# A change to a kernel

A Trainium2 kernel in Tile. Each change is traced through the code before it is run; then its result is given, and at the end why.

## The inputs

From the reference program:

~~~python
D_MODEL = 1024
BATCH = 1
SEQ = 256
DEPTH = 2
CHUNK = 64
WINDOW = 128
WIN_CHUNKS = WINDOW // CHUNK
BAND = (WIN_CHUNKS + 1) * CHUNK
HEAD_DIM = 64
ATTN_WIDTH = D_MODEL // 2
N_Q_HEADS = ATTN_WIDTH // HEAD_DIM
N_KV_HEADS = N_Q_HEADS // 4
KV_WIDTH = N_KV_HEADS * HEAD_DIM
LRU_WIDTH = D_MODEL
LRU_BLOCKS = 16
LRU_BLOCK = LRU_WIDTH // LRU_BLOCKS
CONV_WIDTH = 4
LRU_C = 8.0
N_MEM = 256
MEM_HEADS = 4
MEM_WIDTH = D_MODEL // 2
MEM_HEAD_DIM = MEM_WIDTH // MEM_HEADS
N_BRANCH = 3
D_FF = 11 * D_MODEL // 4
EPS = 1e-6
IN_WIDTH = ATTN_WIDTH + 2 * KV_WIDTH + 2 * LRU_WIDTH + MEM_WIDTH + N_BRANCH * D_MODEL
kernel_name = 'hybrid_swa_rglru_memory_macaron'
~~~

The reference program's inputs, by name, type and shape:

~~~text
x: float32 [1, 256, 1024]
mem: float32 [1, 256, 1024]
ffn1_norm: float32 [2, 1024]
ffn1_w_gate: float32 [2, 1024, 2816]
ffn1_w_up: float32 [2, 1024, 2816]
ffn1_w_down: float32 [2, 2816, 1024]
mix_norm: float32 [2, 1024]
w_in: float32 [2, 1024, 6400]
gate_bias: float32 [2, 3072]
attn_sinks: float32 [2, 8]
w_attn_out: float32 [2, 512, 1024]
conv_w: float32 [2, 4, 1024]
conv_b: float32 [2, 1024]
lru_wa: float32 [2, 16, 64, 64]
lru_ba: float32 [2, 1024]
lru_wx: float32 [2, 16, 64, 64]
lru_bx: float32 [2, 1024]
lru_lambda: float32 [2, 1024]
w_lru_out: float32 [2, 1024, 1024]
mem_norm: float32 [2, 1024]
w_mem_kv: float32 [2, 1024, 1024]
w_mem_out: float32 [2, 512, 1024]
w_out: float32 [2, 1024, 1024]
ffn2_norm: float32 [2, 1024]
ffn2_w_gate: float32 [2, 1024, 2816]
ffn2_w_up: float32 [2, 1024, 2816]
ffn2_w_down: float32 [2, 2816, 1024]
final_norm: float32 [1024]
~~~

## The kernel

This version passes the check below. Parts that the changes do not touch are left out, as marked.

~~~python
import numpy as np
import concourse.bass as bass
import concourse.bacc as bacc
import concourse.tile as tile
from concourse import mybir
from concourse.bass_utils import run_bass_kernel_spmd
F32 = mybir.dt.float32
F32R = mybir.dt.float32r
I32 = mybir.dt.int32
AF = mybir.ActivationFunctionType
ALU = mybir.AluOpType
AX = mybir.AxisListType
D = 1024
S = 256
DEPTH = 2
KT = D // 128
D_FF = 2816
FT = D_FF // 128
N_MEM = 256
NQ = 8
HB = 8
EPS = 1e-6
BIG = 1e30
NBLK = 2 * 1728
NSLAB = NBLK // HB
WIN_SCALE = 0.125
MEM_SCALE = 128.0 ** -0.5
AHEAD = 3
LOAD_AHEAD = 4
C_Q, C_K, C_V, C_XR, C_YR, C_CQ, C_G = 0, 512, 640, 768, 1792, 2816, 3328
VEC8 = ("ffn1_norm", "mix_norm", "ffn2_norm", "mem_norm", "conv_b", "lru_ba", "lru_bx", "lru_lambda")
def vec_layout():
    off, n = {}, 0
    for l in range(DEPTH):
        for v in VEC8:
            off[v, l] = n
            n += 8
        off["gate_bias", l] = n
        n += 24
        off["conv_w", l] = n
        n += 32
        off["attn_sinks", l] = n
        n += 8
    off["final_norm", 0] = n
    n += 8
    return off, n
VOFF, NVEC = vec_layout()
def cols(c):
    return slice(c, c + 128)
class Halves:
    def __init__(self, t, nm, n=KT):
        self.slots = [t.big(nm, F32R, (128, 4, 2, 256)) for _ in range((n + 3) // 4)]
    def both(self, k):
        return self.slots[k // 4][:, k % 4, :, :].rearrange("p a n -> p (a n)")
    def hi(self, k, n=1):
        return self.part(k, n, 0)
    def lo(self, k, n=1):
        return self.part(k, n, 1)
    def part(self, k, n, i):
        s = self.slots[k // 4]
        return s[:, k % 4, i, :] if n == 1 else s[:, k % 4:k % 4 + n, i, :]
class Trunk:
    def __init__(self, tc, xT, memT, wpack, pk, const, outT):
        self.tc, self.nc = tc, tc.nc
        self.xT, self.memT, self.wpack, self.pkd, self.constd, self.outT = xT, memT, wpack, pk, const, outT
        self.order = []
        self.prepped = 0
        self.wtiles = {}
        self.dmaed = 0
        self.relief = 0
        self.stages = {}
        self.now = 0
        self.tasks = []
        self.uid = 0
    def name(self, s):
        self.uid += 1
        return f"{s}_{self.uid}"
    def pools(self, ctx):
        tc = self.tc
        e = ctx.enter_context
        self.pc = e(tc.tile_pool(name="const", bufs=1))
        self.pbig = e(tc.tile_pool(name="big", bufs=14))
        self.ph4 = e(tc.tile_pool(name="h4", bufs=3))
        self.ps2 = e(tc.tile_pool(name="s2", bufs=6))
        self.ps1 = e(tc.tile_pool(name="s1", bufs=3))
        self.psm = e(tc.tile_pool(name="sm", bufs=2))
        self.pst = e(tc.tile_pool(name="stage", bufs=4))
        self.phl = e(tc.tile_pool(name="hl", bufs=5))
        self.pmm = e(tc.tile_pool(name="mm", bufs=3, space=bass.MemoryType.PSUM))
        self.patt = e(tc.tile_pool(name="att", bufs=2, space=bass.MemoryType.PSUM))
    def big(self, nm, dt=F32, shape=(128, 8, 256)):
        return self.pbig.tile(list(shape), dt, tag="big", name=self.name(nm))
    def h4(self, nm, dt=F32, shape=(128, 4, 256)):
        return self.ph4.tile(list(shape), dt, tag="h4", name=self.name(nm))
    def s2(self, nm, dt=F32, shape=(128, 2, 256)):
        return self.ps2.tile(list(shape), dt, tag="s2", name=self.name(nm))
    def s1(self, nm, dt=F32, shape=(128, 256)):
        return self.ps1.tile(list(shape), dt, tag="s1", name=self.name(nm))
    def sm(self, nm, shape=(128, 4)):
        return self.psm.tile(list(shape), F32, tag="sm_" + nm, name=self.name(nm))
    def mm(self, nm):
        return self.pmm.tile([128, 2, 2, 256], F32, tag="mm", name=self.name(nm))
    def att(self, nm):
        return self.patt.tile([128, 512], F32, tag="att", name=self.name(nm))
    def vec(self, v, l, i=None, n=8):
        o = VOFF[v, l]
        return self.pk[:, o:o + n] if i is None else self.pk[:, o + i:o + i + 1]
    def at(self, delay, fn, *a):
        self.uid += 1
        self.tasks.append((self.now + delay, self.uid, lambda: fn(*a)))
    def tick(self):
        self.now += 1
        while True:
            due = sorted(t for t in self.tasks if t[0] <= self.now)
            if not due:
                return
            self.tasks.remove(due[0])
            due[0][2]()
    def flush(self):
        self.now -= 1
        self.tick()
    def load(self, n=1):
        s = self.dmaed
        self.dmaed += 1
        st = self.pst.tile([128, HB * 128], F32, tag="stage", name=f"st_{s}")
        self.stages[s] = st
        for i in range(n):
            c = slice(i * HB * 128 // n, (i + 1) * HB * 128 // n)
            self.nc.sync.dma_start(st[:, c], self.wpack[s][:, c])
            yield
    def prep(self, n=1):
# ... lines 132 to 136 left out
        st = self.stages.pop(s)
        hi = self.phl.tile([128, HB * 128], F32R, tag="hi", name=f"whi_{s}")
        lo = self.phl.tile([128, HB * 128], F32R, tag="lo", name=f"wlo_{s}")
# ... lines 140 to 142 left out
        for i in range(n):
# ... lines 144 to 146 left out
            eng.tensor_tensor(lo[:, c], st[:, c], hi[:, c].bitcast(F32), op=ALU.subtract)
            yield
    def block(self, w, l, rows, cls, n=1):
        i = len(self.order)
        s, j = divmod(i, HB)
        if j == 0:
            while self.prepped <= min(s + AHEAD, NSLAB - 1):
                list(self.prep())
            self.tick()
        for m in range(n):
            self.order.append((w, l, rows, slice(cls.start + 128 * m, cls.start + 128 * m + 128) if n > 1 else cls))
        hi, lo = self.wtiles[s]
        c = slice(j * 128, (j + n) * 128)
        return hi[:, c], lo[:, c]
    def gemm(self, out, blocks, X, ks=None):
        n = len(blocks)
        both = out.rearrange("p a n -> p (a n)")
        for k in range(n) if ks is None else ks:
            hi, lo = self.block(*blocks[k])
            mm = self.nc.tensor.matmul
            mm(both, hi, X.both(k), start=(k == 0), stop=False)
            mm(out[:, 0, :], lo, X.hi(k), start=False, stop=(k == n - 1))
    def pair(self, nm, mk, X):
        ps = self.mm(nm)
        for m in range(2):
            self.gemm(ps[:, m, :, :], mk(m), X)
        return ps
    def singles(self, nm, mk, X):
        self.relief = 2
        for m in range(2):
            ps = self.mm(nm)
            self.gemm(ps[:, 0, :, :], mk(m), X)
            yield m, ps[:, 0:1, :, :]
    def two_pairs(self, nm, mk0, mk1, X):
        ps = [self.mm(nm) for _ in range(2)]
        for ks in (range(0, KT - 2), range(KT - 2, KT)):
            for p, mk in zip(ps, (mk0, mk1)):
                self.gemm(p[:, 0, :, :], mk(0), X, ks)
        for p, mk in zip(ps, (mk0, mk1)):
            self.gemm(p[:, 1, :, :], mk(1), X)
        return ps
    def join(self, dst, ps, then=None, late=False):
        self.nc.scalar.copy(dst, ps[:, :, 1, :])
        def add():
            self.nc.vector.tensor_tensor(dst, ps[:, :, 0, :], dst, op=ALU.add)
            if then:
                then()
        add() if late else self.at(1, add)
    def split(self, src, X, k, n, delay=None):
        hi = lambda: self.nc.scalar.activation(X.hi(k, n), src, AF.Copy)
        lo = lambda: self.nc.vector.tensor_tensor(X.lo(k, n), src, X.hi(k, n).bitcast(F32), op=ALU.subtract)
        if delay is None:
            hi()
            lo()
        else:
            self.at(delay, hi)
            self.at(delay + 1, lo)
    def rstd_a(self, parts, root=False):
        nc = self.nc
        ps = self.att("stat")
        for t in range(2):
            for i, a in enumerate(parts):
                nc.tensor.matmul(ps[:, t:t + 1], a[:, 128 * t:128 * t + 128], self.ones[:, 0:1],
                                 start=(i == 0), stop=(i == len(parts) - 1))
        r, v, t = (self.sm(s, (128, 2)) for s in ("r", "v", "t"))
        V = nc.vector
        V.tensor_scalar(v, ps[:, 0:2], 1.0 / D, EPS, op0=ALU.mult, op1=ALU.add)
        if root:
            nc.scalar.activation(t, v, AF.Sqrt)
            V.reciprocal(r, t)
        else:
            V.tensor_scalar(t.bitcast(I32), v.bitcast(I32), 1, None, op0=ALU.logical_shift_right)
            V.tensor_scalar(r.bitcast(I32), t.bitcast(I32), -1, 0x5F3759DF, op0=ALU.mult, op1=ALU.add)
        for _ in range(1 if root else 3):
            V.tensor_tensor(t, r, r, op=ALU.mult)
            V.scalar_tensor_tensor(t, t, -0.5, v, op0=ALU.mult, op1=ALU.mult)
            V.scalar_tensor_tensor(r, t, 1.5, r, op0=ALU.add, op1=ALU.mult)
        dg = self.s1("dg")
        for t in range(2):
            V.tensor_scalar(dg[:, 128 * t:128 * t + 128], self.ident, r[:, t:t + 1], None, op0=ALU.mult)
        return dg
    def rstd_b(self, dg, R):
        ps = self.att("rst")
        self.nc.tensor.matmul(ps[:, 0:256], self.ones, dg, start=True, stop=True)
        self.nc.vector.tensor_copy(R, ps[:, 0:256])
    class Norm:
        def __init__(self, t, vname, l, split=True):
            self.t, self.acc, self.R, self.v, self.l, self.waiting = t, None, None, vname, l, []
            self.xs, self.sq = None, []
            if split:
                self.xs = Halves(t, "xs")
        def hi_tiles(self, x, k0, n):
            for k in range(k0, k0 + n):
                self.t.nc.scalar.activation(self.xs.hi(k), x[:, k, :], AF.Copy, scale=self.t.vec(self.v, self.l, k))
        def lo_tiles(self, x, k0, n):
            for k in range(k0, k0 + n):
                self.t.nc.vector.scalar_tensor_tensor(
                    self.xs.lo(k), x[:, k, :], self.t.vec(self.v, self.l, k), self.xs.hi(k).bitcast(F32),
                    op0=ALU.mult, op1=ALU.subtract)
        def square(self, x, p):
            t = self.t
            if self.acc is None:
                self.acc = t.ps2.tile([128, 2, 256], F32, tag="acc", name=t.name("acc"), bufs=1)
                sq = self.acc
            else:
                sq = t.s2("sq")
            self.sq.append(sq)
            t.nc.scalar.activation(sq, x[:, 2 * p:2 * p + 2, :], AF.Square)
        def add(self):
            sq = self.sq.pop(0)
            if sq is not self.acc:
                self.t.nc.vector.tensor_tensor(self.acc, self.acc, sq, op=ALU.add)
        def on_pair(self, x, p):
            t = self.t
            if self.xs is not None:
                t.at(1, self.hi_tiles, x, 2 * p, 2)
                t.at(1 if p == 2 else 2, self.lo_tiles, x, 2 * p, 2)
            t.at(1, self.square, x, p)
            t.at(3, self.add)
        def on_last(self, x, k):
            self.hi_tiles(x, k, 1)
            self.lo_tiles(x, k, 1)
            if k == KT - 1:
                self.t.at(1, self.square, x, 3)
                self.t.at(2, self.add)
        def then(self, a, b):
            self.t.at(a, self.a)
            self.t.at(b, self.b)
        def a(self):
            self.dg = self.t.rstd_a([self.acc[:, 0, :], self.acc[:, 1, :]])
        def b(self):
            self.R = self.t.ps1.tile([128, 256], F32, tag="R", name=self.t.name("R"), bufs=2)
            self.t.rstd_b(self.dg, self.R)
            self.R2 = self.R.unsqueeze(1).to_broadcast([128, 2, 256])
            for f in self.waiting:
                f()
        def when(self, f):
            if self.R is None:
                self.waiting.append(f)
            else:
                f()
    def start(self):
# ... lines 289 to 292 left out
        self.pk = self.pc.tile([128, NVEC], F32, name="pk")
        nc.scalar.dma_start(self.pk, self.pkd)
        self.x = self.big("x")
        n0 = self.Norm(self, "ffn1_norm", 0)
        ld = lambda p: nc.sync.dma_start(self.x[:, 2 * p:2 * p + 2, :], self.xT[:, 2 * p:2 * p + 2, :])
        self.cst = self.pc.tile([128, 640], F32, name="cst")
        self.ones, self.ident, self.dist = self.cst[:, 0:128], self.cst[:, 128:256], self.cst[:, 256:640]
        w0, w1 = self.load(2), self.load(2)
        for step in ((ld, 0), (next, w0), (ld, 1), (next, w0), (ld, 2), (next, w1), (next, w1), (ld, 3)):
            step[0](step[1])
        nc.sync.dma_start(self.cst, self.constd)
        def split(p):
            for k, eng in ((2 * p, nc.scalar), (2 * p + 1, nc.vector)):
                hi = n0.xs.hi(k)
                g = self.vec(n0.v, 0, k)
                if k % 2:
                    nc.vector.tensor_scalar(hi, self.x[:, k, :], g, None, op0=ALU.mult)
                else:
                    nc.scalar.activation(hi, self.x[:, k, :], AF.Copy, scale=g)
            n0.lo_tiles(self.x, 2 * p, 2)
        w0, w1 = self.prep(4), self.prep(4)
        for f, a in ((split, 0), (next, w0), (next, w0), (split, 1), (next, w0), (next, w0), (split, 2),
                     (next, w1), (next, w1), (next, w1), (next, w1), (split, 3)):
            f(a)
        for p in range(4):
            self.at(1 + p // 2, n0.square, self.x, p)
            self.at(2 + p // 2, n0.add)
        n0.then(6, 8)
        return n0
    def lru_consts(self):
        nc, V = self.nc, self.nc.vector
        lc = self.pc.tile([128, 10, 8 * DEPTH], F32, name="lc")
        col = iter(range(10))
        t = lambda nm: lc[:, next(col), :]
        y, ab, z, s, s2, w, acc = (t(f"lc{i}") for i in range(7))
        self.cv, self.cvn, self.cv2 = t("cv"), t("cvn"), t("cv2")
        for l in range(DEPTH):
            V.tensor_scalar(y[:, 8 * l:8 * l + 8], self.vec("lru_lambda", l), -1.0, None, op0=ALU.mult)
        N = 9
        def step1():
            V.scalar_tensor_tensor(ab, y, -1.0, y, op0=ALU.mult, op1=ALU.max)
            nc.scalar.activation(z, ab, AF.Exp, scale=-1.0)
        def step2():
            V.tensor_scalar(s, z, 2.0, None, op0=ALU.add)
            V.reciprocal(w, s)
            V.tensor_tensor(s, z, w, op=ALU.mult)
            V.tensor_tensor(s2, s, s, op=ALU.mult)
            V.tensor_scalar(acc, s2, 1.0 / (2 * N + 1), 1.0 / (2 * N - 1), op0=ALU.mult, op1=ALU.add)
        def series(ks):
            for k in ks:
                V.tensor_tensor(acc, acc, s2, op=ALU.mult)
                V.tensor_scalar(acc, acc, 1.0 / (2 * k + 1), None, op0=ALU.add)
        def step3():
            V.tensor_tensor(acc, acc, s, op=ALU.mult)
            V.tensor_scalar(y, y, 0.0, None, op0=ALU.max)
            V.scalar_tensor_tensor(acc, acc, 2.0, y, op0=ALU.mult, op1=ALU.add)
            V.tensor_scalar(self.cv, acc, -8.0, None, op0=ALU.mult)
            V.tensor_scalar(self.cvn, acc, 8.0, None, op0=ALU.mult)
            V.tensor_scalar(self.cv2, acc, -16.0, None, op0=ALU.mult)
        step1()
        self.at(1, step2)
        self.at(3, series, range(N - 2, N - 5, -1))
        self.at(5, series, range(N - 5, N - 8, -1))
        self.at(7, series, range(N - 8, -1, -1))
        self.at(9, step3)
    def load_mem(self):
        self.mem = self.big("mem")
        self.nc.sync.dma_start(self.mem, self.memT)
    def mem_norm(self):
        n = self.Norm(self, "mem_norm", 0, split=False)
        self.load_mem()
        for p in range(4):
            self.at(5 + p, n.square, self.mem, p)
            self.at(6 + p, n.add)
        def b():
            self.Rm = self.pc.tile([128, 256], F32, name="Rm")
            self.rstd_b(n.dg, self.Rm)
        self.at(11, n.a)
        self.at(14, b)
    def mem_split(self, l):
        m = self.mem
        n = self.Norm(self, "mem_norm", l)
        for p in range(4):
            mp = m[:, 2 * p:2 * p + 2, :]
            R2 = self.Rm.unsqueeze(1).to_broadcast([128, 2, 256])
            self.at(2 * p, lambda mp=mp: self.nc.gpsimd.tensor_tensor(mp, mp, R2, op=ALU.mult))
            self.at(2 * p + 3, n.hi_tiles, m, 2 * p, 2)
            self.at(2 * p + 4, n.lo_tiles, m, 2 * p, 2)
        self.mn = n.xs
    def ffn(self, l, w, norm, nxt, last=False):
        nc, V = self.nc, self.nc.vector
        h = Halves(self, "h", FT)
        kb = lambda nm, fp: (lambda m: [(f"{w}_{nm}", l, cols(128 * k), cols(128 * (2 * fp + m))) for k in range(KT)])
        def gate(pg):
            g = self.s2("g")
            def rest():
                V.tensor_tensor(g, g, norm.R2, op=ALU.mult)
                self.at(1, lambda: nc.scalar.activation(g, g, AF.Silu))
            self.join(g, pg, lambda: norm.when(rest))
            return g
        def up(pu, g, fp):
            u = self.s2("u")
            if fp == FT // 2 - 1:
                self.join(u, pu, late=True)
                V.tensor_tensor(u, u, norm.R2, op=ALU.mult)
                V.tensor_tensor(u, u, g, op=ALU.mult)
                self.at(1, self.split, u, h, 2 * fp, 2)
                return
            def rest():
                nc.gpsimd.tensor_tensor(u, u, norm.R2, op=ALU.mult)
                self.at(2, lambda: V.tensor_tensor(u, u, g, op=ALU.mult))
                self.split(u, h, 2 * fp, 2, delay=3)
            self.join(u, pu, lambda: norm.when(rest))
        for fp in range(FT // 2):
            if fp == 0:
                pg, pu = self.two_pairs("pgu", kb("w_gate", fp), kb("w_up", fp), norm.xs)
                g = gate(pg)
            else:
                g = gate(self.pair("pg", kb("w_gate", fp), norm.xs))
                pu = self.pair("pu", kb("w_up", fp), norm.xs)
            up(pu, g, fp)
        n = self.Norm(self, *nxt)
        down = lambda mp: (lambda m: [(f"{w}_w_down", l, cols(128 * f), cols(128 * (2 * mp + m))) for f in range(FT)])
        if last:
            return self.finish(n, down, h)
        for mp in range(3):
            self.half_step(self.x[:, 2 * mp:2 * mp + 2, :], self.pair("pd", down(mp), h))
            n.on_pair(self.x, mp)
        for m, ps in self.singles("pd", down(3), h):
            self.half_step(self.x[:, 6 + m:7 + m, :], ps)
            n.on_last(self.x, 6 + m)
        return n
    def half_step(self, xp, ps):
        for i in range(2):
            self.nc.vector.scalar_tensor_tensor(xp, ps[:, :, i, :], 0.5, xp, op0=ALU.mult, op1=ALU.add)
    def finish(self, n, down, h):
        nc, V, A, G = self.nc, self.nc.vector, self.nc.scalar, self.nc.gpsimd
        x = self.x
        g = lambda k: self.vec("final_norm", 0, k)
        xg = self.big("xg")
        def gain(p):
            for k in (2 * p, 2 * p + 1):
                A.activation(xg[:, k, :], x[:, k, :], AF.Copy, scale=g(k))
        for mp in range(3):
            self.half_step(x[:, 2 * mp:2 * mp + 2, :], self.pair("pd", down(mp), h))
            n.on_pair(x, mp)
            self.at(1, gain, mp)
        warm = self.sm("warm")
        A.activation(warm, self.ident[:, 0:4], AF.Sqrt)
        sq = self.s2("sq")
        for m, ps in self.singles("pd", down(3), h):
            k = 6 + m
            self.half_step(x[:, k:k + 1, :], ps)
            V.tensor_tensor(sq[:, m, :], x[:, k, :], x[:, k, :], op=ALU.mult)
            A.activation(xg[:, k, :], x[:, k, :], AF.Copy, scale=g(k))
        while self.tasks:
            self.tick()
        dg = self.rstd_a([n.acc[:, 0, :], n.acc[:, 1, :], sq[:, 0, :], sq[:, 1, :]], root=True)
        R = self.att("rst")[:, 0:256]
        nc.tensor.matmul(R, self.ones, dg, start=True, stop=True)
        for p in range(4):
            s = slice(2 * p, 2 * p + 2)
            V.tensor_tensor(xg[:, s, :], xg[:, s, :], R.unsqueeze(1).to_broadcast([128, 2, 256]), op=ALU.mult)
            (nc.sync, nc.scalar)[p % 2].dma_start(self.outT[:, s, :], xg[:, s, :])
    def mem_kv(self, l):
        nc = self.nc
        assert len(self.order) % 4 == 0
        self.mkv = self.big("mkv")
        kT = self.mkv[:, 0:4, :]
        v = self.mkv[:, 4:8, :].rearrange("p (t a) n -> p t (a n)", t=2)
        for p in range(2):
            ps = self.pair("mk", lambda m: [("w_mem_kv", l, cols(128 * k), cols(128 * (2 * p + m)))
                                            for k in range(KT)], self.mn)
            self.join(kT[:, 2 * p:2 * p + 2, :], ps)
        ps = self.mm("mv").rearrange("p t a n -> p t (a n)")
        for k in range(KT):
            hi, lo = self.block("w_mem_kv", l, cols(128 * k), cols(512), n=4)
            for t in range(2):
                xh, xl = (a[:, 128 * t:128 * t + 128] for a in (self.mn.hi(k), self.mn.lo(k)))
                nc.tensor.matmul(ps[:, t, :], xh, hi, start=(k == 0), stop=False)
                nc.tensor.matmul(ps[:, t, :], xh, lo, start=False, stop=False)
                nc.tensor.matmul(ps[:, t, :], xl, hi, start=False, stop=(k == KT - 1))
        for t in range(2):
            nc.scalar.copy(v[:, t, :], ps[:, t, :])
        self.mk, self.mv = kT, v
    def mix(self, l, norm, nxt):
        nc, V, A, G = self.nc, self.nc.vector, self.nc.scalar, self.nc.gpsimd
        w = lambda base, p: (lambda m: [("w_in", l, cols(128 * k), cols(base + 128 * (2 * p + m))) for k in range(KT)])
        sl = lambda p: slice(2 * p, 2 * p + 2)
        xr, xc = self.big("xr"), self.big("xc")
        xcs = Halves(self, "xcs")
        def project(dst, ps, eng=G):
            mult = lambda: eng.tensor_tensor(dst, dst, norm.R2, op=ALU.mult)
            self.join(dst, ps, lambda: norm.when(mult))
# ... lines 487 to 490 left out
            def first():
                for c in (2 * p, 2 * p + 1):
                    A.activation(xc[:, c, :], xr[:, c, :], AF.Identity, scale=tap(c, 3), bias=self.vec("conv_b", l, c))
            def others(c):
                for d in (1, 2, 3):
                    V.scalar_tensor_tensor(xc[:, c, d:], xr[:, c, :256 - d], tap(c, 3 - d), xc[:, c, d:],
                                           op0=ALU.mult, op1=ALU.add)
# ... lines 498 to 519 left out
        kv = self.ps2.tile([128, 2, 256], F32, tag="kv", name=self.name("kv"), bufs=1)
        ps = self.pair("pkv", w(C_K, 0), norm.xs)
        project(kv, ps, V)
        vt = self.ps1.tile([128, 2, 128], F32, tag="vt", name=self.name("vt"), bufs=1)
        def v_transpose():
            ps = self.att("pvt")
            for t in range(2):
                nc.tensor.transpose(ps[:, 128 * t:128 * t + 128], kv[:, 1, 128 * t:128 * t + 128], self.ident)
            A.copy(vt.rearrange("p a n -> p (a n)"), ps[:, 0:256])
        self.at(4, v_transpose)
        qcq = self.big("qcq")
# ... lines 531 to 538 left out
        def decay(c):
            cv = lambda t: t[:, 8 * l + c:8 * l + c + 1]
            e2, nth = self.s1("e2"), self.s1("nth")
            A.activation(e2, r[:, c, :], AF.Exp, scale=cv(self.cv2))
            A.activation(nth, r[:, c, :], AF.Tanh, scale=cv(self.cvn))
            A.activation(a[:, c, :], r[:, c, :], AF.Exp, scale=cv(self.cv))
            V.scalar_tensor_tensor(ms[:, c, :], e2, 1.0, nth, op0=ALU.add, op1=ALU.mult)
            G.tensor_scalar(ms[:, c, :], ms[:, c, :], 0.0, None, op0=ALU.max)
# ... lines 547 to 550 left out
        T_LRU = 21
        yr = self.big("yr")
        hv = lambda q: slice(4 * q, 4 * q + 4)
        def root(q):
            h = hv(q)
            A.activation(ms[:, h, :], ms[:, h, :], AF.Sqrt)
        def drive(q):
            h = hv(q)
            V.memset(ms[:, h, 0:1], 1.0)
            V.tensor_tensor(ms[:, h, :], ms[:, h, :], gi[:, h, :], op=ALU.mult)
        def scan(c):
            V.tensor_tensor_scan(gi[:, c, :], a[:, c, :], ms[:, c, :], 0.0, op0=ALU.mult, op1=ALU.add)
        def gelu(q):
            A.activation(yr[:, hv(q), :], yr[:, hv(q), :], AF.Gelu_apprx_tanh)
        def gated(q):
            h = hv(q)
            if q == 0:
                out["R"] = Halves(self, "R")
            V.tensor_tensor(yr[:, h, :], yr[:, h, :], gi[:, h, :], op=ALU.mult)
            self.split(yr[:, h, :], out["R"], 4 * q, 4, delay=1)
# ... lines 571 to 578 left out
        for p in range(4):
            ps = self.pair("pyr", w(C_YR, p), norm.xs)
            project(yr[:, sl(p), :], ps)
        gates = []
        def sig(g, p):
            for c in (2 * p, 2 * p + 1):
                A.activation(gates[g][:, c, :], gates[g][:, c, :], AF.Sigmoid, bias=self.vec("gate_bias", l, 8 * g + c))
# ... lines 586 to 588 left out
        for g in range(3):
            gt = self.big(f"g{g}")
            gates.append(gt)
            for p in range(4):
                ps = self.pair("pgt", w(C_G + 1024 * g, p), norm.xs)
                project(gt[:, sl(p), :], ps)
                if g == 2:
                    self.at(3, sig, g, p)
        xm = Halves(self, "m")
        while any(k not in out for k in "ACR"):
            self.tick()
        for p in range(4):
            acc = None
            for nm, gt, X, n in (("w_attn_out", gates[0], out["A"], 4), ("w_mem_out", gates[2], out["C"], 4),
                                 ("w_lru_out", gates[1], out["R"], KT)):
                rows = (lambda k: ("q", k)) if nm == "w_attn_out" else (lambda k: cols(128 * k))
                mk = lambda m: [(nm, l, rows(k), cols(128 * (2 * p + m))) for k in range(n)]
                t = self.s2("gated")
                if p == 3 and gt is gates[1]:
                    for m, ps in self.singles("pbr", mk, X):
                        tm, one = t[:, m:m + 1, :], slice(6 + m, 7 + m)
                        self.join(tm, ps, late=True)
                        V.tensor_tensor(tm, tm, gt[:, one, :], op=ALU.mult)
                        V.tensor_tensor(tm, tm, acc[:, m:m + 1, :], op=ALU.add)
                        self.split(tm[:, 0, :], xm, 6 + m, 1)
                    continue
                def gated(t=t, gt=gt, acc=acc, p=p):
                    eng = V if gt is gates[1] or p == 3 else G
                    eng.tensor_tensor(t, t, gt[:, sl(p), :], op=ALU.mult)
                    if acc is not None:
                        eng.tensor_tensor(t, t, acc, op=ALU.add)
                self.join(t, self.pair("pbr", mk, X), gated)
                acc = t
            if p < 3:
                self.split(acc, xm, 2 * p, 2, delay=2)
        n = self.Norm(self, *nxt)
        wo = lambda p: (lambda m: [("w_out", l, cols(128 * k), cols(128 * (2 * p + m))) for k in range(KT)])
        def add(k, n_, ps):
            xp = self.x[:, k:k + n_, :]
            for i in range(2):
                V.tensor_tensor(xp, ps[:, :, i, :], xp, op=ALU.add)
        for p, ps in enumerate(self.two_pairs("pwo", wo(0), wo(1), xm)):
            add(2 * p, 2, ps)
            n.on_pair(self.x, p)
        add(4, 2, self.pair("pwo", wo(2), xm))
        n.on_pair(self.x, 2)
        for m, ps in self.singles("pwo", wo(3), xm):
            add(6 + m, 1, ps)
            n.on_last(self.x, 6 + m)
        return n
    def attention_tasks(self, l, kv, vt, qcq, out):
        nc, V, A, T, G = self.nc, self.nc.vector, self.nc.scalar, self.nc.tensor, self.nc.gpsimd
        k = kv[:, 0, :]
        sinks = self.vec("attn_sinks", l)
        st = {}
        def win_scores(qt, g):
            n = 128 * (qt + 1)
            qs = slice(128 * qt, 128 * qt + 128)
            gp = slice(64 * g, 64 * g + 64)
            P = self.h4("P")
            d = self.dist[:, 0:128] if qt == 0 else self.dist[:, 128:384]
            for i in range(qt + 1):
                ps = self.att("ws").rearrange("p (a n) -> p a n", n=n)
                js = range(4) if qt == 0 else range(2 * i, 2 * i + 2)
                for j in js:
                    T.matmul(ps[:, j - js[0], :], qcq[gp, j, qs], k[gp, 0:n], start=True, stop=True)
                for j in js:
                    V.scalar_tensor_tensor(P[:, j, 0:n], d, -8.0 * 2.0 ** -(4 * g + j + 1), ps[:, j - js[0], :],
                                           op0=ALU.mult, op1=ALU.add)
            mx, ng, es, den = (self.sm(s) for s in ("mx", "ng", "es", "den"))
            sk = sinks[:, 4 * g:4 * g + 4]
            V.tensor_reduce(mx, P[:, :, 0:n], axis=AX.X, op=ALU.max)
            V.scalar_tensor_tensor(mx, mx, WIN_SCALE, sk, op0=ALU.mult, op1=ALU.max)
            V.tensor_scalar(ng, mx, -1.0, None, op0=ALU.mult)
            V.tensor_tensor(es, sk, mx, op=ALU.subtract)
            st["w", qt, g] = (P, ng, es, den)
        def win_exp(qt, g):
            n = 128 * (qt + 1)
            P, ng, es, den = st["w", qt, g]
            for j in range(4):
                A.activation(P[:, j, 0:n], P[:, j, 0:n], AF.Exp, scale=WIN_SCALE, bias=ng[:, j:j + 1],
                             accum_out=den[:, j:j + 1])
            A.activation(es, es, AF.Exp)
        def diagonals(den):
            V.reciprocal(den, den)
            dg = self.s2("dgh", F32, (128, 4, 128))
            V.tensor_tensor(dg, self.ident.unsqueeze(1).to_broadcast([128, 4, 128]),
                            den.unsqueeze(2).to_broadcast([128, 4, 128]), op=ALU.mult)
            return dg
        def win_norm(qt, g):
            P, ng, es, den = st["w", qt, g]
            V.tensor_tensor(den, den, es, op=ALU.add)
            st["w", qt, g] = (P, diagonals(den))
        def win_transpose(qt, g):
            P, dg = st.pop(("w", qt, g))
            if "P0" not in st:
                st["P0"] = self.big("PT0", F32, (128, 2, 4, 256))
                st["P1"] = self.h4("PT1", F32, (128, 2, 4, 128))
            for t in range(qt + 1):
                ps = self.att("wt").rearrange("p (a n) -> p a n", n=128)
                for j in range(4):
                    T.matmul(ps[:, j, :], P[:, j, 128 * t:128 * t + 128], dg[:, j, :], start=True, stop=True)
                A.copy(st["P0"][:, g, :, 128 * qt:128 * qt + 128] if t == 0 else st["P1"][:, g, :, :], ps)
        def win_values():
            out["A"] = Halves(self, "A", 4)
            ps = self.mm("wv").rearrange("p a b n -> p (a b) n")
            for j in range(4):
                for t in range(2):
                    for g in range(2):
                        gp = slice(64 * g, 64 * g + 64)
                        if t == 0:
                            T.matmul(ps[gp, j, :], vt[:, 0, gp], st["P0"][:, g, j, :], start=True, stop=False)
                        else:
                            T.matmul(ps[gp, j, 128:256], vt[:, 1, gp], st["P1"][:, g, j, :], start=False, stop=True)
            self.split(ps, out["A"], 0, 4, delay=0)
        def mem_scores(qt):
            qs = slice(128 * qt, 128 * qt + 128)
            ng, den = self.sm("ng"), self.sm("den")
            tiles = []
            for i in range(2):
                ps = self.att("ms").rearrange("p (a n) -> p a n", n=256)
                tiles.append(ps)
                for h in range(2):
                    T.matmul(ps[:, h, :], qcq[:, 4 + 2 * i + h, qs], self.mk[:, 2 * i + h, :], start=True, stop=True)
                V.tensor_reduce(ng[:, 2 * i:2 * i + 2], ps, axis=AX.X, op=ALU.max)
            V.tensor_scalar(ng, ng, -MEM_SCALE, None, op0=ALU.mult)
            st["m", qt] = (tiles, ng, den)
        def mem_exp(qt):
            tiles, ng, den = st["m", qt]
            P = self.h4("P")
            for h in range(4):
                A.activation(P[:, h, :], tiles[h // 2][:, h % 2, :], AF.Exp, scale=MEM_SCALE, bias=ng[:, h:h + 1],
                             accum_out=den[:, h:h + 1])
            st["m", qt] = (P, den)
        def mem_norm(qt):
            P, den = st["m", qt]
            st["m", qt] = (P, diagonals(den))
        def mem_transpose(qt):
            P, dg = st.pop(("m", qt))
            if "M" not in st:
                st["M"] = self.big("MT", F32, (128, 4, 2, 256))
            for t in range(2):
                ps = self.att("mt").rearrange("p (a n) -> p a n", n=128)
                for h in range(4):
                    T.matmul(ps[:, h, :], P[:, h, 128 * t:128 * t + 128], dg[:, h, :], start=True, stop=True)
                A.copy(st["M"][:, :, t, 128 * qt:128 * qt + 128], ps)
        def mem_values():
            out["C"] = Halves(self, "C", 4)
            ps = self.mm("mv").rearrange("p a b n -> p (a b) n")
            for h in range(4):
                for t in range(2):
                    T.matmul(ps[:, h, :], self.mv[:, t, 128 * h:128 * h + 128], st["M"][:, h, t, :],
                             start=(t == 0), stop=(t == 1))
            self.split(ps, out["C"], 0, 4, delay=0)
        for (qt, g), ts in (((0, 0), (1, 3, 4, 7)), ((0, 1), (3, 5, 6, 9)), ((1, 0), (10, 12, 13, 15)),
                            ((1, 1), (13, 15, 16, 18))):
            for t, f in zip(ts, (win_scores, win_exp, win_norm, win_transpose)):
                self.at(t, f, qt, g)
        for qt, ts in enumerate(((16, 17, 19, 22), (19, 20, 22, 24))):
            for t, f in zip(ts, (mem_scores, mem_exp, mem_norm, mem_transpose)):
                self.at(t, f, qt)
        self.at(20, win_values)
        self.at(26, mem_values)
    def run(self):
        nc = self.nc
        n = self.start()
        for l in range(DEPTH):
            if l == 0:
                self.at(10, self.mem_norm)
                self.at(26, self.mem_split, 0)
                self.at(32, self.lru_consts)
            else:
                self.at(10, self.load_mem)
                self.at(14, self.mem_split, 1)
            n = self.ffn(l, "ffn1", n, ("mix_norm", l))
            n.then(4, 6)
            self.mem_kv(l)
            n = self.mix(l, n, ("ffn2_norm", l))
            n.then(4, 6)
            last = l + 1 == DEPTH
            n = self.ffn(l, "ffn2", n, ("final_norm", 0, False) if last else ("ffn1_norm", l + 1), last)
            if not last:
                n.then(4, 6)
        assert len(self.order) == NBLK
QROWS = [np.r_[64 * j:64 * j + 64, 256 + 64 * j:256 + 64 * j + 64] for j in range(4)]
def pack_weights(order, inp):
# ... lines 775 to 788 left out
def pack_vectors(inp):
    pk = np.zeros((128, NVEC), np.float32)
    for (v, l), o in VOFF.items():
        if v == "final_norm":
            a = inp[v].reshape(8, 128).T
        elif v == "attn_sinks":
            a = np.broadcast_to(inp[v][l], (128, 8))
        else:
            a = inp[v][l].reshape(-1, 128).T
        pk[:, o:o + a.shape[1]] = a
    return pk
def constants():
    i = np.arange(256)
    dist = np.abs(i[:, None] - i[None, :]).astype(np.float32)
    qc, kc = i[:, None] // 64, i[None, :] // 64
    dist[(kc > qc) | (kc < qc - 2)] = BIG
    return np.concatenate([np.ones((128, 128)), np.eye(128), dist[:128, :128], dist[128:, :]], axis=1).astype(np.float32)
def feature_major(a):
    return np.ascontiguousarray(a.reshape(S, KT, 128).transpose(2, 1, 0))
def kernel(**inputs):
# ... lines 809 to 811 left out
    d_in = lambda nm, shape: nc.dram_tensor(nm, shape, F32, kind="ExternalInput").ap()
# ... lines 813 to 815 left out
    outT = nc.dram_tensor("outT", (128, KT, S), F32, kind="ExternalOutput").ap()
# ... lines 817 to 833 left out
~~~

## The check

Each version is built for the chip and then run in the instruction-level simulator with its race detector on. The run must end, and the outputs must be finite and agree with the reference within bounds. A version can fail by a data race, a semaphore race, a deadlock, NaN or inf, wrong values, a read of memory that it has not written, or a refusal by the build. The simulator fills memory that was never written with NaN and refuses most reads of bytes that still belong to an earlier tile. Tile gives a tile its slot at its first write; tiles of one tag take their slots in the order in which the code first writes them, while other ready work may be reordered; a deadlock over slots is found when the kernel is built.

## Change 1, to the kernel above

~~~diff
--- before.py
+++ after.py
@@ -26,7 +26,7 @@
 WIN_SCALE = 0.125
 MEM_SCALE = 128.0 ** -0.5
 AHEAD = 3
-LOAD_AHEAD = 4
+LOAD_AHEAD = 5
 C_Q, C_K, C_V, C_XR, C_YR, C_CQ, C_G = 0, 512, 640, 768, 1792, 2816, 3328
 VEC8 = ("ffn1_norm", "mix_norm", "ffn2_norm", "mem_norm", "conv_b", "lru_ba", "lru_bx", "lru_lambda")
 def vec_layout():
@@ -81,10 +81,10 @@
         self.pc = e(tc.tile_pool(name="const", bufs=1))
         self.pbig = e(tc.tile_pool(name="big", bufs=14))
         self.ph4 = e(tc.tile_pool(name="h4", bufs=3))
-        self.ps2 = e(tc.tile_pool(name="s2", bufs=6))
+        self.ps2 = e(tc.tile_pool(name="s2", bufs=4))
         self.ps1 = e(tc.tile_pool(name="s1", bufs=3))
         self.psm = e(tc.tile_pool(name="sm", bufs=2))
-        self.pst = e(tc.tile_pool(name="stage", bufs=4))
+        self.pst = e(tc.tile_pool(name="stage", bufs=5))
         self.phl = e(tc.tile_pool(name="hl", bufs=5))
         self.pmm = e(tc.tile_pool(name="mm", bufs=3, space=bass.MemoryType.PSUM))
         self.patt = e(tc.tile_pool(name="att", bufs=2, space=bass.MemoryType.PSUM))
@@ -173,17 +173,24 @@
         return ps
     def singles(self, nm, mk, X):
         self.relief = 2
+        mm = self.nc.tensor.matmul
         for m in range(2):
-            ps = self.mm(nm)
-            self.gemm(ps[:, 0, :, :], mk(m), X)
-            yield m, ps[:, 0:1, :, :]
+            out = self.mm(nm)[:, 0, 0, :]
+            blocks = mk(m)
+            for k, b in enumerate(blocks):
+                hi, lo = self.block(*b)
+                mm(out, hi, X.hi(k), start=(k == 0), stop=False)
+                mm(out, hi, X.lo(k), start=False, stop=False)
+                mm(out, lo, X.hi(k), start=False, stop=(k == len(blocks) - 1))
+            yield m, out
     def two_pairs(self, nm, mk0, mk1, X):
         ps = [self.mm(nm) for _ in range(2)]
-        for ks in (range(0, KT - 2), range(KT - 2, KT)):
-            for p, mk in zip(ps, (mk0, mk1)):
-                self.gemm(p[:, 0, :, :], mk(0), X, ks)
-        for p, mk in zip(ps, (mk0, mk1)):
-            self.gemm(p[:, 1, :, :], mk(1), X)
+        early, late = range(KT - 2), range(KT - 2, KT)
+        tiles = [(p[:, m, :, :], mk(m)) for p, mk in zip(ps, (mk0, mk1)) for m in range(2)]
+        for ks in (early, late):
+            for out, blocks in tiles[:3]:
+                self.gemm(out, blocks, X, ks)
+        self.gemm(*tiles[3], X)
         return ps
     def join(self, dst, ps, then=None, late=False):
         self.nc.scalar.copy(dst, ps[:, :, 1, :])
@@ -202,17 +209,16 @@
             self.at(delay, hi)
             self.at(delay + 1, lo)
     def rstd_a(self, parts, root=False):
-        nc = self.nc
         ps = self.att("stat")
         for t in range(2):
             for i, a in enumerate(parts):
-                nc.tensor.matmul(ps[:, t:t + 1], a[:, 128 * t:128 * t + 128], self.ones[:, 0:1],
-                                 start=(i == 0), stop=(i == len(parts) - 1))
+                self.nc.tensor.matmul(ps[:, t:t + 1], a[:, 128 * t:128 * t + 128], self.ones[:, 0:1],
+                                      start=(i == 0), stop=(i == len(parts) - 1))
         r, v, t = (self.sm(s, (128, 2)) for s in ("r", "v", "t"))
-        V = nc.vector
+        V = self.nc.vector
         V.tensor_scalar(v, ps[:, 0:2], 1.0 / D, EPS, op0=ALU.mult, op1=ALU.add)
         if root:
-            nc.scalar.activation(t, v, AF.Sqrt)
+            self.nc.scalar.activation(t, v, AF.Sqrt)
             V.reciprocal(r, t)
         else:
             V.tensor_scalar(t.bitcast(I32), v.bitcast(I32), 1, None, op0=ALU.logical_shift_right)
@@ -221,14 +227,15 @@
             V.tensor_tensor(t, r, r, op=ALU.mult)
             V.scalar_tensor_tensor(t, t, -0.5, v, op0=ALU.mult, op1=ALU.mult)
             V.scalar_tensor_tensor(r, t, 1.5, r, op0=ALU.add, op1=ALU.mult)
-        dg = self.s1("dg")
+        return r
+    def rstd_b(self, r, R=None):
+        ps = self.att("rst")
         for t in range(2):
-            V.tensor_scalar(dg[:, 128 * t:128 * t + 128], self.ident, r[:, t:t + 1], None, op0=ALU.mult)
-        return dg
-    def rstd_b(self, dg, R):
-        ps = self.att("rst")
-        self.nc.tensor.matmul(ps[:, 0:256], self.ones, dg, start=True, stop=True)
-        self.nc.vector.tensor_copy(R, ps[:, 0:256])
+            self.nc.tensor.matmul(ps[:, 128 * t:128 * t + 128], r[:, t:t + 1].to_broadcast([128, 128]), self.ident,
+                                  start=True, stop=True)
+        if R is not None:
+            self.nc.vector.tensor_copy(R, ps[:, 0:256])
+        return ps[:, 0:256]
     class Norm:
         def __init__(self, t, vname, l, split=True):
             self.t, self.acc, self.R, self.v, self.l, self.waiting = t, None, None, vname, l, []
@@ -244,18 +251,21 @@
                     self.xs.lo(k), x[:, k, :], self.t.vec(self.v, self.l, k), self.xs.hi(k).bitcast(F32),
                     op0=ALU.mult, op1=ALU.subtract)
         def square(self, x, p):
+            sq = self.t.s2("sq")
+            self.sq.append(sq)
+            self.t.nc.scalar.activation(sq, x[:, 2 * p:2 * p + 2, :], AF.Square)
+        def add(self):
             t = self.t
+            parts = [self.sq[0][:, m, :] for m in range(2)]
+            self.sq.pop(0)
             if self.acc is None:
-                self.acc = t.ps2.tile([128, 2, 256], F32, tag="acc", name=t.name("acc"), bufs=1)
-                sq = self.acc
+                self.acc = t.ps1.tile([128, 256], F32, tag="acc", name=t.name("acc"), bufs=1)
             else:
-                sq = t.s2("sq")
-            self.sq.append(sq)
-            t.nc.scalar.activation(sq, x[:, 2 * p:2 * p + 2, :], AF.Square)
-        def add(self):
-            sq = self.sq.pop(0)
-            if sq is not self.acc:
-                self.t.nc.vector.tensor_tensor(self.acc, self.acc, sq, op=ALU.add)
+                parts = [self.acc] + parts
+            a = parts[0]
+            for b in parts[1:]:
+                t.nc.vector.tensor_tensor(self.acc, a, b, op=ALU.add)
+                a = self.acc
         def on_pair(self, x, p):
             t = self.t
             if self.xs is not None:
@@ -273,10 +283,10 @@
             self.t.at(a, self.a)
             self.t.at(b, self.b)
         def a(self):
-            self.dg = self.t.rstd_a([self.acc[:, 0, :], self.acc[:, 1, :]])
+            self.r = self.t.rstd_a([self.acc])
         def b(self):
             self.R = self.t.ps1.tile([128, 256], F32, tag="R", name=self.t.name("R"), bufs=2)
-            self.t.rstd_b(self.dg, self.R)
+            self.t.rstd_b(self.r, self.R)
             self.R2 = self.R.unsqueeze(1).to_broadcast([128, 2, 256])
             for f in self.waiting:
                 f()
@@ -366,7 +376,7 @@
             self.at(6 + p, n.add)
         def b():
             self.Rm = self.pc.tile([128, 256], F32, name="Rm")
-            self.rstd_b(n.dg, self.Rm)
+            self.rstd_b(n.r, self.Rm)
         self.at(11, n.a)
         self.at(14, b)
     def mem_split(self, l):
@@ -419,7 +429,7 @@
             self.half_step(self.x[:, 2 * mp:2 * mp + 2, :], self.pair("pd", down(mp), h))
             n.on_pair(self.x, mp)
         for m, ps in self.singles("pd", down(3), h):
-            self.half_step(self.x[:, 6 + m:7 + m, :], ps)
+            V.scalar_tensor_tensor(self.x[:, 6 + m, :], ps, 0.5, self.x[:, 6 + m, :], op0=ALU.mult, op1=ALU.add)
             n.on_last(self.x, 6 + m)
         return n
     def half_step(self, xp, ps):
@@ -441,19 +451,19 @@
         A.activation(warm, self.ident[:, 0:4], AF.Sqrt)
         sq = self.s2("sq")
         for m, ps in self.singles("pd", down(3), h):
-            k = 6 + m
-            self.half_step(x[:, k:k + 1, :], ps)
-            V.tensor_tensor(sq[:, m, :], x[:, k, :], x[:, k, :], op=ALU.mult)
-            A.activation(xg[:, k, :], x[:, k, :], AF.Copy, scale=g(k))
+            xk = x[:, 6 + m, :]
+            V.scalar_tensor_tensor(xk, ps, 0.5, xk, op0=ALU.mult, op1=ALU.add)
+            V.tensor_tensor(sq[:, m, :], xk, xk, op=ALU.mult)
+            if m == 0:
+                V.tensor_tensor(n.acc, n.acc, sq[:, 0, :], op=ALU.add)
+            A.activation(xg[:, 6 + m, :], xk, AF.Copy, scale=g(6 + m))
         while self.tasks:
             self.tick()
-        dg = self.rstd_a([n.acc[:, 0, :], n.acc[:, 1, :], sq[:, 0, :], sq[:, 1, :]], root=True)
-        R = self.att("rst")[:, 0:256]
-        nc.tensor.matmul(R, self.ones, dg, start=True, stop=True)
+        R = self.rstd_b(self.rstd_a([n.acc, sq[:, 1, :]], root=True)).unsqueeze(1).to_broadcast([128, 2, 256])
         for p in range(4):
-            s = slice(2 * p, 2 * p + 2)
-            V.tensor_tensor(xg[:, s, :], xg[:, s, :], R.unsqueeze(1).to_broadcast([128, 2, 256]), op=ALU.mult)
-            (nc.sync, nc.scalar)[p % 2].dma_start(self.outT[:, s, :], xg[:, s, :])
+            xp = xg[:, 2 * p:2 * p + 2, :]
+            V.tensor_tensor(xp, xp, R, op=ALU.mult)
+            (nc.sync, nc.scalar)[p % 2].dma_start(self.outT[:, 2 * p:2 * p + 2, :], xp)
     def mem_kv(self, l):
         nc = self.nc
         assert len(self.order) % 4 == 0
@@ -606,11 +616,10 @@
                 t = self.s2("gated")
                 if p == 3 and gt is gates[1]:
                     for m, ps in self.singles("pbr", mk, X):
-                        tm, one = t[:, m:m + 1, :], slice(6 + m, 7 + m)
-                        self.join(tm, ps, late=True)
-                        V.tensor_tensor(tm, tm, gt[:, one, :], op=ALU.mult)
-                        V.tensor_tensor(tm, tm, acc[:, m:m + 1, :], op=ALU.add)
-                        self.split(tm[:, 0, :], xm, 6 + m, 1)
+                        tm = t[:, m, :]
+                        V.tensor_tensor(tm, ps, gt[:, 6 + m, :], op=ALU.mult)
+                        V.tensor_tensor(tm, tm, acc[:, m, :], op=ALU.add)
+                        self.split(tm, xm, 6 + m, 1)
                     continue
                 def gated(t=t, gt=gt, acc=acc, p=p):
                     eng = V if gt is gates[1] or p == 3 else G
@@ -623,17 +632,16 @@
                 self.split(acc, xm, 2 * p, 2, delay=2)
         n = self.Norm(self, *nxt)
         wo = lambda p: (lambda m: [("w_out", l, cols(128 * k), cols(128 * (2 * p + m))) for k in range(KT)])
-        def add(k, n_, ps):
-            xp = self.x[:, k:k + n_, :]
+        def add(p, ps):
+            xp = self.x[:, sl(p), :]
             for i in range(2):
                 V.tensor_tensor(xp, ps[:, :, i, :], xp, op=ALU.add)
+            n.on_pair(self.x, p)
         for p, ps in enumerate(self.two_pairs("pwo", wo(0), wo(1), xm)):
-            add(2 * p, 2, ps)
-            n.on_pair(self.x, p)
-        add(4, 2, self.pair("pwo", wo(2), xm))
-        n.on_pair(self.x, 2)
+            add(p, ps)
+        add(2, self.pair("pwo", wo(2), xm))
         for m, ps in self.singles("pwo", wo(3), xm):
-            add(6 + m, 1, ps)
+            V.tensor_tensor(self.x[:, 6 + m, :], ps, self.x[:, 6 + m, :], op=ALU.add)
             n.on_last(self.x, 6 + m)
         return n
     def attention_tasks(self, l, kv, vt, qcq, out):
@@ -641,20 +649,22 @@
         k = kv[:, 0, :]
         sinks = self.vec("attn_sinks", l)
         st = {}
-        def win_scores(qt, g):
+        def win_scores(qt, g, js):
             n = 128 * (qt + 1)
             qs = slice(128 * qt, 128 * qt + 128)
             gp = slice(64 * g, 64 * g + 64)
-            P = self.h4("P")
+            P = self.h4("P") if js[0] == 0 else st["w", qt, g]
+            st["w", qt, g] = P
             d = self.dist[:, 0:128] if qt == 0 else self.dist[:, 128:384]
-            for i in range(qt + 1):
-                ps = self.att("ws").rearrange("p (a n) -> p a n", n=n)
-                js = range(4) if qt == 0 else range(2 * i, 2 * i + 2)
-                for j in js:
-                    T.matmul(ps[:, j - js[0], :], qcq[gp, j, qs], k[gp, 0:n], start=True, stop=True)
-                for j in js:
-                    V.scalar_tensor_tensor(P[:, j, 0:n], d, -8.0 * 2.0 ** -(4 * g + j + 1), ps[:, j - js[0], :],
-                                           op0=ALU.mult, op1=ALU.add)
+            ps = self.att("ws").rearrange("p (a n) -> p a n", n=n)
+            for j in js:
+                T.matmul(ps[:, j - js[0], :], qcq[gp, j, qs], k[gp, 0:n], start=True, stop=True)
+            for j in js:
+                V.scalar_tensor_tensor(P[:, j, 0:n], d, -8.0 * 2.0 ** -(4 * g + j + 1), ps[:, j - js[0], :],
+                                       op0=ALU.mult, op1=ALU.add)
+        def win_max(qt, g):
+            n = 128 * (qt + 1)
+            P = st["w", qt, g]
             mx, ng, es, den = (self.sm(s) for s in ("mx", "ng", "es", "den"))
             sk = sinks[:, 4 * g:4 * g + 4]
             V.tensor_reduce(mx, P[:, :, 0:n], axis=AX.X, op=ALU.max)
@@ -742,7 +752,10 @@
             self.split(ps, out["C"], 0, 4, delay=0)
         for (qt, g), ts in (((0, 0), (1, 3, 4, 7)), ((0, 1), (3, 5, 6, 9)), ((1, 0), (10, 12, 13, 15)),
                             ((1, 1), (13, 15, 16, 18))):
-            for t, f in zip(ts, (win_scores, win_exp, win_norm, win_transpose)):
+            for i in range(qt + 1):
+                self.at(ts[0] + i, win_scores, qt, g, range(2 * i, 2 * i + 2) if qt else range(4))
+            self.at(ts[0] + qt, win_max, qt, g)
+            for t, f in zip(ts[1:], (win_exp, win_norm, win_transpose)):
                 self.at(t, f, qt, g)
         for qt, ts in enumerate(((16, 17, 19, 22), (19, 20, 22, 24))):
             for t, f in zip(ts, (mem_scores, mem_exp, mem_norm, mem_transpose)):
~~~

### Trace

1. The diff, in order:
   - `LOAD_AHEAD` goes 4→5. Pool `stage` goes 4→5 slots and pool `s2` goes 6→4.
   - `singles` accumulates three products into one [128,256] PSUM region.
   - `two_pairs` opens three tiles at once.
   - `rstd_a` returns `r`; `rstd_b` broadcasts `r` with two matmuls against `ident`; `dg` is gone.
   - `square`/`add`: every square uses tag `s2`, and `acc` becomes [128,256] in `ps1`.
   - `a`, `b`, `mem_norm`, both FFN tails, the `pbr` and `pwo` tails follow the new shapes.
   - `win_scores` is cut into score calls plus `win_max`.

2. Space. `HB * 128` fp32 is 4096 bytes, so the extra stage slot adds 4 KiB. Two fewer `s2` slots free 4 KiB, and `acc` shrinks from 2 KiB to 1 KiB. The total falls by 1 KiB. PSUM is unchanged: 3×2 banks plus 2 banks, 8 in all.

3. Stage depth. Could loading five ahead outrun the slots? Bound and slots were 4 and 4 and are now 5 and 5. The loop in `prep` that uses the bound is left out; the printed lines show the same margin.

4. `singles`. `self.mm(nm)[:, 0, 0, :]` is 256 fp32 columns of one bank. `hi` is [128,128], `X.hi(k)` and `X.lo(k)` are [128,256]. At k=0 the first product has start, the other two accumulate on the same columns; at the last k the third has stop. It computes hi·hi + hi·lo + lo·hi, the same three products. Each consumer has one PSUM input: `V.scalar_tensor_tensor(xk, ps, 0.5, xk, ...)`, `V.tensor_tensor(tm, ps, gt[:, 6 + m, :], ...)`, and the `pwo` add. All operands are [128,256]. VectorE may take one PSUM tensor, so these are legal, and no second half is left unadded.

5. `two_pairs`. Do three open groups clear each other's accumulate bits? The Trainium skill's PSUM page says a first matmul clears bits over its whole 2 KiB bank. `[128, 2, 2, 256]` spans two banks, and index `m` selects the bank. The open groups are p0 m0, p0 m1, p1 m0: three banks. Early runs k 0..5, late k 6,7, so start is at k=0 and stop at k=7. `tiles[3]` then runs all eight. The weight order is recorded as `block` is called, and 32 blocks remain 32, giving four ticks. First writes go p0 then p1, as the tiles were created.

6. Reads of `X` in `two_pairs`. After mix, `on_pair(2)` falls at T−2 and its hi and lo at T−1; k 6 and 7 are written at once by `on_last`. For `xm`, the p=2 split lands two and three ticks after its lru pair, while p=3 supplies four ticks (1+1+2). All writes precede the reads in code.

7. `rstd_b`. The result is out[m,n] = Σk r[k]·ident[k,n] = r[n], in columns 128t+n: the row the old `ones`×diag matmul gave. Is the zero-step stationary operand legal? It is an SBUF fp32 view with the partition dimension stepping one row and a free step of 0. Dim 0 carries the partitions, as the SBUF rule demands, and the code already takes zero-step views as operands; nothing printed forbids it for the stationary side. This remains the least familiar operand. The two groups use disjoint columns and each finishes in one matmul, so the second start's clearing of bits does no harm.

8. Life of `r`. Tag `sm_r` has two slots. n0 uses it from tick 6 to 8, the memory norm from 21 to 24, later norms with `n.then(4, 6)` from T+4 to T+6. No two overlap beyond two slots. `mem_norm` now reads `n.r`; no printed use of `n.dg` remains.

9. `add`. The first call finds `acc` None and writes half 0 + half 1 of `sq`; later calls add two halves to `acc`. Nothing reads it unwritten. Its single slot is reused by the memory norm at tick 16, after n0's `a` at 6; the mix norm begins after that memory `a` at 21. In `finish` the m=0 square joins `n.acc`, the remaining tasks drain by `while self.tasks`, and `sq[:, 1, :]` is passed separately. All eight blocks are counted once.

10. Four `s2` slots: can a first write need a tile whose later accesses come after it in code? Layer 0 is tightest. `two_pairs` ends at 4, writing g0,u0; g1 is written at 6 and u1 at 8. `b` runs in tick 8 and releases the waiting functions. That is four live: g0,u0,g1,u1. `u0*g0` runs in tick 10, before g2 is written after that tick. u0's lo runs in tick 12, before u2. Four suffice.

11. The memory squares then enter at ticks 15 to 18. Steadily g_f lives 4f+2 to 4f+7 and u_f lives 4f+4 to 4f+9.
   - Tick 15: the square has the lower uid, so it precedes `u2*g2`; live g2,u2,g3,sq: four.
   - Tick 16: its add runs before the next square; then u3 is written: u2,g3,sq,u3, four.
   - Tick 17: u2,g3,u3,sq, four, before u2's lo.
   - Tick 18: g3,u3,sq,g4, four.
   - Tick 19: the last add frees one.

   The peak is exactly four, so code order itself is a schedule without a cycle.

12. Other `s2` users. In mix, `dgh` lives 4–7, 6–9, 13–15, 16–18, 19–22, 22–24: at most two. The gated tiles peak at three (old lru sum, new attention, new memory). Norm squares peak at two. Some mix lines are left out, and no `s2` use there can be counted.

13. Window scores. For qt=1,g=0, heads 0,1 run at 10, heads 2,3 at 11, then `win_max` at 11 by uid, exp at 12. For g=1: 13, 14, 14, 15. `st` holds P until `win_max` stores the tuple that `win_exp` unpacks. For qt=0 both run in one tick, scores first. `h4` live tiles at 15: P(1,0), P(1,1), PT1; at 17 and 20 also three, matching `bufs=3`. The att slots held by `mem_scores` span 16–17 and 19–20, and no score call falls there.

14. The forecast is a pass. The riskiest place is the `s2` count in layer 0, filled to exactly four; it closes because `sorted(t for t in self.tasks if t[0] <= self.now)` runs each add before the next square and the V multiply before g2's copy. The remaining doubt lies in the zero-step stationary operand and the unprinted lines.

Verdict before the run: it passes the check (chance of passing: 87 in 100).

### Result

The version passed the check.

## Why change 1 passed

A near version deadlocked:

~~~text
DeadlockException: Deadlock detected!
Tile g_68_449 (needed by I-450, InstTensorCopy from kernel.py::190) is waiting for a slot of tag 's2' of pool 's2' (bufs=4); all of that tag's slots are held by g_31_269, g_41_341, u_33_271, u_44_389.
Tile st_18_478 (needed by I-479, InstDMACopy from kernel.py::129) is waiting for a slot of tag 'stage' of pool 'stage' (bufs=5); all of that tag's slots are held by st_13_344, st_14_367, st_15_392, st_16_423, st_17_452.
If the tiles on a line above must be live at the same time, raise bufs= for their tag or give some of them another tag.
  line 826, in kernel: with tile.TileContext(nc) as tc:
~~~

From that version to this one (the hunks that bear on the fault; 9 others are left out):

~~~diff
--- before.py
+++ after.py
@@ -322,5 +328,5 @@
             self.at(1 + p // 2, n0.square, self.x, p)
             self.at(2 + p // 2, n0.add)
-        n0.then(6, 9)
+        n0.then(6, 8)
         return n0
     def lru_consts(self):
~~~

The place most likely to break was tag `s2`, cut from six slots to four, in the first FFN. At code time `g0` and `u0` are written at tick 4, `g1` at 6 and `u1` at 8: all four slots are full. `g2` is written by the ScalarE copy in `join` after tick 10, so one of those tiles needs its last access in code before that. `n0.then(6, 8)` provides it: `b` runs in tick 8, the waiting `rest` of `u0` schedules `u*g` two ticks later, and in tick 10 `g0` is read for the last time, before `g2`.

The near version had `n0.then(6, 9)`. Its `u0*g0` moved to tick 11, after `g2`'s copy. The message shows exactly that: a `g` tile needed by an `InstTensorCopy` waits for `s2` (bufs=4), held by two `g` and two `u` tiles. The `stage` line is likely a consequence, with later weight preparation stuck behind the same stall.

The rule, from the message and Tile's slot order, is that when every slot of a tag is held, a further tile of that tag can be first written only if the last access of one of the holders does not itself depend on that write or wait behind it, directly or through other stalled work. The near version deadlocked while building, so nothing reached a chip.

The trace in hindsight. Step 10 decided it: `b` in tick 8, `u0*g0` in tick 10, `g2` written after. The near message confirms its four live tiles. Step 11's recount holds too: u2, g2, g3 and sq at tick 15; four again at 16, 17 and 18. Steps 3 and 12 leaned on left-out lines (`prep`, parts of `mix`). The pass settles, in the simulator, the doubt about the zero-step stationary operand in step 7; on a chip it was not run.

To carry over. When a change lowers a tag's slot count, list, tick by tick, the live tiles of that tag, also past the first time a deferred release (here the norm's `b`) runs, and check that, wherever all slots are held, the last access of one of the holders precedes the next first write in code.
